# A change to a kernel

A Trainium2 kernel in raw Bass. Each change is traced through the code before it is run; then its result is given, and at the end why.

## The inputs

From the reference program:

~~~python
D_MODEL = 1024
BATCH = 1
SEQ = 256
DEPTH = 1
PLE_DIM = 256
D_POOL = 512
POOL_WINDOWS = (2, 4, 8, 16)
N_POOL_GROUPS = len(POOL_WINDOWS)
POOL_GROUP = D_POOL // N_POOL_GROUPS
D_ATTN = D_MODEL - D_POOL
N_HEADS = 8
HEAD_DIM = D_ATTN // N_HEADS
MOBA_BLOCK = 256
MOBA_TOPK = 3
Q_CHUNK = 32
NUM_BUCKETS = 32
MAX_DISTANCE = 128
D_FF = 2816
CONV_WIDTH = 3
EPS = 1e-6
D_IN = D_POOL + 3 * D_ATTN
DEPTH_2 = 2
CONV_WIDTH_2 = 512
CONV_K = 3
SWA_HEADS = 8
SWA_KV_HEADS = 2
SWA_HEAD_DIM = 64
WINDOW = 128
SWA_BLOCK = 128
GLA_HEADS = 4
GLA_DK = 64
GLA_DV = 128
GLA_GATE_RANK = 16
GLA_GATE_TAU = 16.0
GLA_CHUNK = 64
MLA_HEADS = 4
MLA_Q_RANK = 256
MLA_KV_RANK = 128
MLA_NOPE = 64
MLA_ROPE = 32
MLA_V = 128
MLA_BLOCK = 128
ROPE_THETA = 10000.0
D_FF_2 = ((-(-8 * D_MODEL // 3) + 255) // 256) * 256
ALPHA = (2.0 * DEPTH_2) ** 0.25
BETA = (8.0 * DEPTH_2) ** -0.25
LN_EPS = 1e-5
RMS_EPS = 1e-6
N_EVEN = (DEPTH_2 + 1) // 2
N_ODD = DEPTH_2 // 2
EVEN_IN = sum(EVEN_SPLITS)
def setup_inputs(seed=0):
    out = dict(first_inputs(seed))
    for name, value in second_inputs(seed + 1).items():
        if name != "x":
            out[name + "_2"] = value
    return out
def setup_inputs(seed=0):
    import zlib
    import numpy as np
    out = dict(_drawn_inputs(seed))
    spreads = {}
    factors = {'conv_b': 3.52,
     'ev_sinks_2': 8.0,
     'od_gla_w_gate_2': 3.902,
     'od_gla_b_gate_2': 8.0,
     'od_gla_norm_g_2': 8.0,
     'od_mla_q_norm_g_2': 8.0,
     'od_mla_kv_norm_g_2': 8.0}
    for name, (base, spread) in spreads.items():
        noise = np.random.default_rng([zlib.crc32(name.encode()), seed]).standard_normal(out[name].shape)
        drawn = base * np.exp(spread * noise) if base else spread * noise
        out[name] = __import__('jax').numpy.asarray(drawn.astype(out[name].dtype))
    for name, factor in factors.items():
        out[name] = (out[name] * factor).astype(out[name].dtype)
    return out
~~~

## The kernel

This version passes the check below. Parts that the changes do not touch are left out, as marked.

~~~python
from contextlib import ExitStack
import math
import numpy as np
import concourse.bass as bass
from concourse import mybir
F32 = mybir.dt.float32
F32R = mybir.dt.float32r
U8 = mybir.dt.uint8
ALU = mybir.AluOpType
ACT = mybir.ActivationFunctionType
AX_X = mybir.AxisListType.X
P = 128
SEQ = 256
D = 1024
NCH = D // P
# ... lines 16 to 20 left out
RMS_EPS, LN_EPS = 1e-6, 1e-5
BUCKETS, MAX_DISTANCE = 32, 128
# ... lines 23 to 39 left out
def centred(u):
# ... lines 41 to 68 left out
class Chain:
    def __init__(self, eng, sem):
        self.eng, self.sem, self.count = eng, sem, Cursor()
    def done(self, ins):
        self.count.n += 1
        return ins.then_inc(self.sem, 1)
    def settle(self):
        self.eng.wait_ge(self.sem, self.count.at())
def build(nc, d, out):
    with ExitStack() as ctx:
        def sb(name, shape, dt=F32):
            return ctx.enter_context(nc.sbuf_tensor(name, shape, dt))
# ... lines 81 to 94 left out
        sq = sb("sq", [P, NCH, SEQ])
        proj = sb("proj", [P, 16, SEQ])
        vtok = sb("vtok", [P, 2, 512])
        rinv = sb("rinv", [P, 512])
        tok_var = sb("tok_var", [P, 8])
        tok_rinv = sb("tok_rinv", [P, 8])
        tok_ffn = sb("tok_ffn", [P, 2])
        row_sq = sb("row_sq", [P, 4])
        row_var = sb("row_var", [P, 2])
# ... lines 104 to 109 stand in the diff
        row_mean = sb("row_mean", [P, SLOTS])
        shift_col = sb("shift_col", [P, 4])
# ... lines 112 to 115 left out
        mean_w = sb("mean_w", [P, 3, P])
# ... lines 117 to 125 left out
        ps = ctx.enter_context(nc.psum_tensor("ps", [P, 8, 512], F32))
# ... lines 127 to 146 left out
        gained = sq[:, :, :].rearrange("p a b -> p (a b)").rearrange("p (t n) -> p t n", t=2)
        result = y[:, :, :].rearrange("p a b -> p (a b)").rearrange("p (t n) -> p t n", t=2)
        wide = bias[:, :, :].rearrange("p a b -> p (a b)")
# ... lines 150 to 153 left out
        y_tok = y[:, :, :].rearrange("p a b -> p (a b)").rearrange("p (t n) -> p t n", t=2)
        gla_o = proj[:, 12:16, :].rearrange("p (a c) t -> p a (c t)", a=2)
# ... lines 156 to 162 stand in the diff
            level_done level_kept v_copied gla_out gla_sq gla_copied gla_normed gr_done
            mla_sq mla_normed rinv_ready mla_hi mla_split rope_done mla_evac
            shift_hi x_own x_scaled x_normed x_summed x_mean x_mean_copied x_centred vop_hi vop_lo
            act_step dve_step result_ready acc_done rinv_copied out_stored""".split()
        S = {n: sem(n) for n in names}
# ... lines 168 to 174 stand in the diff
        def chunk(b, c):
            return ps[:, b, c * SEQ:c * SEQ + SEQ]
        def acc(c):
            return chunk(c // 2, c % 2)
        def pair(t, i):
            return t[:, 2 * i:2 * i + 2, :]
# ... lines 181 to 199 left out
        def _(sp):
            sp.dma_start(vec[:], d["vec"]).then_inc(S["vec_loaded"], 16)
            sp.dma_start(pair(x, 0), pair(d["x"], 0)).then_inc(x_loaded[0], 16)
            sp.dma_start(raw[:, 0, :], d["stream"][0]).then_inc(raw_loaded[0], 16)
            for i in range(1, 4):
                sp.dma_start(pair(x, i), pair(d["x"], i)).then_inc(x_loaded[i], 16)
# ... lines 206 to 227 left out
        def _(pool):
            own = Chain(pool, S["x_own"])
            def chained(ins):
                own.done(ins)
                own.settle()
            def inverse_root(i):
                n = STATISTICS[i]
                pool.wait_ge(S["var_ready"], i + 1)
                m = pool.tensor_tensor(tok_rinv[:, 0:n], tok_var[:, 0:n], minus_half[:, 0:n], ALU.pow)
                m.then_inc(S["tok_rinv_ready"], 1)
# ... lines 238 to 241 left out
                                       ).then_inc(S["row_root_ready"], 1)
            pool.memset(mean_w[:, 0, :], 1.0 / D).then_inc(S["pool_const"], 1)
# ... lines 244 to 249 stand in the diff
            inverse_root(0)
            pool.wait_ge(S["table_copied"], 1)
            pool.dma_start(scratch.ap().rearrange("h (a b) -> h a b", a=2), table).then_inc(S["table_stored"], 16)
            pool.wait_ge(S["table_stored"], 16)
            pool.dma_start(bias[:, :, P:384], bass.AP(scratch, 0, [[1, P], [384, HEADS], [1, SEQ]])
                           ).then_inc(S["bias_loaded"], 16)
            pool.dma_start(bias[:, :, 0:P], bass.AP(scratch, P, [[1, P], [384, HEADS], [1, P]])
                           ).then_inc(S["bias_loaded"], 16)
            pool.wait_ge(S["late_loaded"], 16 * len(late_consts))
            pool.tensor_copy(gmask[:], gmask_f).then_inc(S["pool_const"], 1)
# ... lines 260 to 262 left out
            def sum_x(j=None):
# ... lines 264 to 267 left out
                pool.tensor_tensor(x_sum[:, 0, :], x_sum[:, 0, :], x_sum[:, 1, :], ALU.add).then_inc(S["x_summed"], 1)
# ... lines 269 to 273 left out
            def normed_x(gain, shift, layer, scaled, j):
                pool.wait_ge(S["rinv_copied"], scaled)
                for i in range(4):
                    chunk_passed(j + 2 + i)
                    own.done(pool.tensor_tensor(pair(sq, i), pair(y, i), over(rinv[:, 0:SEQ], 2), ALU.mult))
                own.settle()
                for c in range(NCH):
                    chunk_passed(j + 6 + c)
                    pool.tensor_scalar(x[:, c, :], sq[:, c, :], vcol(gain, layer * 8 + c),
                                       vcol(shift, layer * 8 + c), ALU.mult, ALU.add).then_inc(S["x_normed"], 1)
                norms[0] += 1
                pool.wait_ge(S["x_normed"], 8 * norms[0])
# ... lines 286 to 307 stand in the diff
        @block.tensor
        def _(pe):
# ... lines 310 to 320 left out
            def first_chunks(o, p, operand, hi=op_hi, lo=op_lo):
                slots = (unit.n % SLOTS, (unit.n + 1) % SLOTS)
                for part in (((0,), (1,)) if operand == 0 else ((0, 1),)):
                    pe.wait_ge(S["split_done"], unit.at(part[-1] + 1))
                    for k in range(NCH):
                        if k % 2 == 0:
                            pe.wait_ge(S["norm_hi"], 4 * operand + k // 2 + 1)
# ... lines 328 to 332 left out
                for k in range(NCH):
                    if k % 2 == 0:
                        pe.wait_ge(S["operand_ready"], 4 * operand + k // 2 + 1)
# ... lines 336 to 340 left out
            def out_chunk(o, hi=op_hi, lo=op_lo, half=None):
                s = take()
                for k in range(NCH) if half is None else range(4 * half, 4 * half + 4):
                    w = slice(k * P, k * P + P)
                    m = three(o, w_hi[:, s, w], w_lo[:, s, w], hi[:, k, :], lo[:, k, :], k == 0, k == NCH - 1)
                if half != 0:
                    given(m)
            def row_chunk(xh, xl, first, last, half=None):
                s = take()
                for t in range(2) if half is None else (half,):
                    a, b = xh[:, t * P:t * P + P], xl[:, t * P:t * P + P]
                    for f in range(2):
# ... lines 353 to 355 left out
                        m = pe.matmul(bank(2 * t + f), b, w_hi[:, s, n], start=False, stop=last,
                                      skip_group_check=True)
# ... lines 358 to 386 left out
            def in_chunk(xh, xl, first, last, by_bank=True, half=None, base=0):
                s = take()
                for c in range(NCH) if half is None else range(4 * half, 4 * half + 4):
                    w = slice(c * P, c * P + P)
                    m = three(chunk(base + c // 2, c % 2), w_hi[:, s, w], w_lo[:, s, w], xh, xl, first and c % 2 == 0, last,
                              skip_group_check=True)
# ... lines 393 to 408 left out
            def mean_of_x(o):
# ... lines 410 to 412 left out
                pe.matmul(o, mean_w[:, 0, :], x_sum[:, 0, :], start=True, stop=True).then_inc(S["x_mean"], 1)
# ... lines 414 to 417 left out
            def token_means(b, cols):
                parts = [(col, w, src) for col, w, chunks in cols for src in chunks]
                for i, (col, w, src) in enumerate(parts):
                    src = src() if callable(src) else src
                    for t in range(2):
                        m = pe.matmul(ps[:, b, col + t:col + t + 1], src[:, t * P:t * P + P], mean_w[:, w, 0:1],
# ... lines 424 to 435 stand in the diff
                pe.wait_ge(S["tok_rinv_ready"], spreads[0])
                for i, (col, b, at) in enumerate(places):
# ... lines 438 to 444 stand in the diff
                        pe.wait_ge(S["x_centred"], 12 + c // 2 + 1)
                    for t in range(2):
                        pe.matmul(ps[:, 2 * t + c // 4, c % 4 * P:c % 4 * P + P], x[:, c, t * P:t * P + P], alpha_ident[:],
                                  start=False, stop=False, skip_group_check=True)
            def feed_forward(operand, free, scaled, shifted=True, final=False):
                hi, lo, n = (op_hi_wide, op_lo_wide, SEQ + 2) if shifted else (op_hi, op_lo, SEQ)
                def up(c):
                    out_chunk(bank(4 + 2 * c, 0, n), hi, lo)
                    out_chunk(bank(5 + 2 * c, 0, n), hi, lo)
                def down(c, j, first=False, last=False):
                    pe.wait_ge(S["h_ready"], j)
# ... lines 456 to 465 stand in the diff
                down(0, j + 1, first=True)
# ... lines 467 to 514 left out
            def pair_values(g, v):
# ... lines 516 to 521 left out
                for e in range(2):
                    m = pe.matmul(ps[rows[e], 7, 384:512], v(e, 1), t[:, e, SEQ:384], start=False, stop=True,
                                  skip_group_check=True)
# ... lines 525 to 528 left out
            def mix_filler(c, mixed, half=None):
                pe.wait_ge(S["mix_ready"], mixed)
                in_chunk(mix_hi[:, c, :], mix_lo[:, c, :], c == 0, c == 7, half=half)
            for c in range(12):
                if c >= 4:
                    pe.wait_ge(S["evac"], EV_IN + c - 3)
                if c == 0:
                    first_chunks(chunk(0, 0), chunk(1, 0), 0)
                elif c > 1:
                    out_chunk(chunk(c % 4, 0))
# ... lines 539 to 549 stand in the diff
                pair_values(p, lambda e, t: vtok[:, t, p * P + e * 64:p * P + e * 64 + 64])
            for i in range(4):
                if i == 3:
                    pe.wait_ge(S["evac"], EV_IN + 12)
                    moba_scores(0)
                token_unit(512, op_hi, op_lo, 2 * i, 2, i == 3, banks=(6, 7))
                if i == 1:
                    pe.wait_ge(S["late_loaded"], 16 * len(late_consts))
                    pe.wait_ge(S["pooled"], 1)
                    pe.wait_ge(S["evac"], EV_IN + 10)
# ... lines 560 to 564 left out
            pe.wait_ge(S["evac"], EV_IN + 14)
# ... lines 566 to 590 left out
            pe.wait_ge(S["x_ready"], 8)
# ... lines 592 to 598 left out
            for c in range(18):
                if c >= 4:
                    pe.wait_ge(S["evac"], EV_EVEN + c - 3)
# ... lines 602 to 614 left out
            pe.wait_ge(S["evac"], EV_EVEN + 17)
            swa_scores(0)
            pe.wait_ge(S["evac"], EV_EVEN + 18)
# ... lines 618 to 624 left out
            pe.wait_ge(S["evac"], EV_EVEN + 19)
# ... lines 626 to 656 left out
            def diagonal():
                pe.wait_ge(S["evac"], EV_ODD + 5)
# ... lines 659 to 680 left out
            raw_operand = (op_hi_wide, op_lo_wide)
            for c in range(10):
                if c >= 3:
                    pe.wait_ge(S["evac"], EV_ODD + c - 2)
                if c == 0:
                    pe.wait_ge(S["z_ready"], 8)
# ... lines 687 to 695 stand in the diff
                    m.then_inc(S["gate_z"], 1)
                if c > 2:
                    out_chunk(bank(c % 3, 0, SEQ + 2), *raw_operand)
# ... lines 699 to 707 left out
            pe.wait_ge(S["evac"], EV_ODD + 9)
# ... lines 709 to 718 left out
            pe.wait_ge(S["evac"], EV_ODD + 10)
# ... lines 720 to 762 left out
            def mla_values(p):
# ... lines 764 to 766 left out
                for e in range(2):
                    h = 2 * p + e
                    pe.matmul(bank(4 + e, 0, SEQ), mv[:, 0, h * P:h * P + P], t[:, e, 0:SEQ], start=True, stop=False,
                              skip_group_check=True)
                    m = pe.matmul(bank(4 + e, P, P), mv[:, 1, h * P:h * P + P], t[:, e, SEQ:384], start=False, stop=True,
                                  skip_group_check=True)
# ... lines 773 to 800 left out
        def _(act):
# ... lines 802 to 817 left out
            def step(ahead=True):
                if ahead:
                    split_hi()
                unit.n += 1
# ... lines 822 to 827 left out
                else:
                    unit_done()
# ... lines 830 to 835 stand in the diff
                    act.activation(pair(sq, b), bank2(b), ACT.Square, scale=D ** -0.5, accum_out=row_sq[:, b:b + 1]
                                   ).then_inc(S["row_sq_ready"], 1)
# ... lines 838 to 841 left out
            def operand_piece(dst, src, ready, i):
                act.wait_ge(S[ready], seen[ready] + i + 1)
                act.activation(pair(dst, i), pair(src, i), ACT.Copy).then_inc(S["norm_hi"], 1)
            def operand_hi(src, ready, gain=None):
                for i in range(4):
                    if gain is None:
                        operand_piece(mix_hi, src, ready, i)
                    else:
                        act.wait_ge(S[ready], seen[ready] + i + 1)
                        for c in (2 * i, 2 * i + 1):
                            m = act.activation(op_hi[:, c, :], src[:, c, :], ACT.Copy, scale=vcol(gain, c))
                        m.then_inc(S["norm_hi"], 1)
# ... lines 854 to 859 stand in the diff
                accs[0] += 3
                act.wait_ge(S["units_done"], unit.at(-2))
                act.activation(op_hi_wide[:, :, SEQ:], vcol(shift, layer * 8, 8).unsqueeze(2).to_broadcast([P, NCH, 2]),
                               ACT.Copy).then_inc(S["shift_hi"], 1)
                for i in range(4):
                    act.wait_ge(S["z_ready"], ln[0] * 4 + i + 1)
                    for c in (2 * i, 2 * i + 1):
                        m = act.activation(op_hi[:, c, :], y[:, c, :], ACT.Copy, scale=vcol(gain, layer * 8 + c))
# ... lines 868 to 873 stand in the diff
                act.wait_ge(S["x_mean"], n)
                act.activation(x_mean_sb, chunk(b, 0), ACT.Copy).then_inc(S["x_mean_copied"], 1)
            def copy_out(dst, src, func=ACT.Copy, scale=1.0):
                act.activation(dst, src, func, scale=scale).then_inc(S["evac"], 1)
            def pair_exp(g, sink):
# ... lines 879 to 882 left out
                for b, cols in enumerate((slice(0, P), slice(P, 384))):
                    for e in range(2):
                        i = 2 * b + e
                        m = act.activation(pair_logit[:, r, e, cols], pair_logit[:, r, e, cols], ACT.Exp,
                                           bias=pair_stat[:, r, i:i + 1], accum_out=pair_stat[:, r, 4 + i:5 + i])
# ... lines 888 to 911 left out
            def feed_forward(convolve, late=0, mean=0):
                j0 = hidden.n
# ... lines 914 to 919 stand in the diff
                    else:
                        m = act.activation(gate[:, c, :], gate_n[:, c, :], ACT.Silu, bias=shift_col[:, c:c + 1])
# ... lines 922 to 952 left out
            act.wait_ge(S["pool_const"], 1)
            own.done(act.activation(first[:], mean_w[:, 0, 0:1], ACT.Copy))
            act.wait_ge(S["vec_loaded"], 16)
            for i in range(4):
# ... lines 957 to 959 left out
                m.then_inc(S["norm_hi"], 1)
                if i == 0:
                    split_hi()
            for _ in range(3):
# ... lines 964 to 977 stand in the diff
            row_squares()
            scaled_row(0)
            operand_hi(x, "x_ready", gain="g_ffn_pre")
# ... lines 981 to 985 left out
            operand_hi(x, "x_ready")
            step()
            step()
            for c in range(NCH):
                step()
                unit_done()
                act.activation(sq[:, c, :], chunk(c % 4, 0), ACT.Sigmoid).then_inc(S["sig_done"], 1)
# ... lines 993 to 1010 left out
            def fade(i):
                act.wait_ge(S["span_done"], i)
                if i > 2:
                    act.wait_ge(S["faded"], i - 2)
# ... lines 1015 to 1020 stand in the diff
                    own.settle()
                    own.done(act.activation(soft, soft, ACT.Exp, scale=-1.0))
                    own.settle()
                    act.activation(soft, soft, ACT.Ln, bias=1.0).then_inc(S["softplus_done"], 1)
                if c == 4:
                    for i in range(4):
                        act.wait_ge(S["x_scaled"], i + 1)
                        for k in (2 * i, 2 * i + 1):
                            act.activation(x[:, k, :], sq[:, k, :], ACT.Identity, bias=vcol("ln_ffn_b", k),
# ... lines 1030 to 1036 left out
                if c == 7:
                    for i in range(4):
                        act.wait_ge(S["x_normed"], 8 + 2 * i + 2)
                        act.activation(pair(mix_hi, i), pair(x, i), ACT.Copy).then_inc(S["vop_hi"], 1)
                if c == 8:
                    act.wait_ge(S["evac"], EV_ODD + 8)
                    own.done(act.activation(sq[:, 4:6, :], proj[:, 0:2, :], ACT.Square))
                    act.activation(sq[:, 6, :], proj[:, 3, :], ACT.Square).then_inc(S["mla_sq"], 1)
# ... lines 1045 to 1063 left out
            act.wait_ge(S["evac"], EV_ODD + 10)
# ... lines 1065 to 1068 left out
            for a in range(2):
                act.activation(pair(sq, a), bank2(2 + a), ACT.Square).then_inc(S["gla_sq"], 1)
# ... lines 1071 to 1073 left out
            for i in range(2):
                step()
                unit_done()
                act.activation(proj[:, 10 + i, :], chunk(7 - i, 0), ACT.Silu).then_inc(S["gr_done"], 1)
# ... lines 1078 to 1105 left out
        def _(dve):
            own = Chain(dve, S["dve_step"])
            unit, split, stats, hidden, head_count, ln = (Cursor() for _ in range(6))
# ... lines 1109 to 1119 left out
            def step(ahead=True):
                if ahead:
                    split_lo()
                unit.n += 1
            def unit_done():
                dve.wait_ge(S["units_done"], unit.at())
            def chained(ins):
                own.done(ins)
                own.settle()
# ... lines 1129 to 1134 left out
            accs = [0]
            def sum_squares(half):
# ... lines 1137 to 1152 stand in the diff
            def lo_piece(i, src, hi=op_hi, lo=op_lo):
                hi_n[0] += 1
                dve.wait_ge(S["norm_hi"], hi_n[0])
                if callable(src):
                    for c in (2 * i, 2 * i + 1):
                        m = src(c)
                else:
                    m = dve.tensor_tensor(pair(lo, i), pair(src, i), fp(pair(hi, i)), ALU.subtract)
                m.then_inc(S["operand_ready"], 1)
            def post_norm(n, gain, eps, operand=None):
                def variance(t):
                    dve.wait_ge(S["row_sq_ready"], 4 * n + 2 * t + 2)
                    dve.tensor_scalar(row_var[:, t:t + 1], row_sq[:, 2 * t:2 * t + 1], row_sq[:, 2 * t + 1:2 * t + 2],
                                      eps(t), ALU.add, ALU.add).then_inc(S["row_var_ready"], 1)
# ... lines 1167 to 1176 left out
                for i in range(4):
# ... lines 1178 to 1180 left out
                    m.then_inc(S["x_ready"], 1)
# ... lines 1182 to 1192 left out
            def last_layer_norm(n):
                def piece(v, t, f):
                    return v[:, t, f * 512:f * 512 + 512]
                def variance(t):
                    dve.wait_ge(S["row_sq_ready"], 4 * n + 2 * t + 2)
                    dve.tensor_scalar(row_var[:, t:t + 1], row_sq[:, 2 * t:2 * t + 1], row_sq[:, 2 * t + 1:2 * t + 2],
                                      LN_EPS, ALU.add, ALU.add).then_inc(S["row_var_ready"], 1)
# ... lines 1200 to 1221 left out
            def layer_norm(gain, shift, layer):
# ... lines 1223 to 1229 left out
                for b in range(4):
                    acc_complete(b)
                    dve.scalar_tensor_tensor(pair(y, b), pair(x, b), ALPHA, bank2(b), ALU.mult, ALU.add
                                             ).then_inc(S["z_ready"], 1)
# ... lines 1234 to 1240 left out
            def put_mix(c, n, src, to_hi=mix_hi, to_lo=mix_lo):
                hi, lo = to_hi[:, c:c + n, :], to_lo[:, c:c + n, :]
                chained(dve.tensor_copy(hi, src))
                dve.tensor_tensor(lo, src, fp(hi), ALU.subtract).then_inc(S["mix_ready"], n)
# ... lines 1245 to 1285 left out
            def pair_mix(g, turned):
                dve.wait_ge(S["pair_summed"], g + 1)
                c = 4 + g % 4
                hi, lo = (v[:, c, :].rearrange("p (t k) -> p t k", t=2) for v in (mix_hi, mix_lo))
                src = ps[:, 6:8, 384:512][:, :, ::-1] if turned else ps[:, 6:8, 384:512]
                chained(dve.tensor_copy(hi, src))
                dve.tensor_tensor(lo, src, fp(hi), ALU.subtract).then_inc(S["mix_ready"], 1)
            def pair_attention(g, tile, turned, sink=False):
# ... lines 1294 to 1308 left out
                step()
# ... lines 1310 to 1319 stand in the diff
                dve.wait_ge(S["p_hi_done"], 1)
                dve.tensor_tensor(p_lo[:], pt[:], fp(p_hi[:]), ALU.subtract).then_inc(S["p_split"], 1)
            def feed_forward(convolve, late=0, deferred=False):
                j0 = hidden.n
                def wcol(at, j):
                    return vec[:, bass.ds(j + (VEC["conv_w"] + at), 1)] if not isinstance(j, int) else \
                        vec[:, j + VEC["conv_w"] + at:j + VEC["conv_w"] + at + 1]
# ... lines 1327 to 1337 stand in the diff
                                step(ahead=False)
                        else:
                            step(ahead=not (late and isinstance(j, int) and j == NFF - 1))
                        if part == 0:
                            unit_done()
                            g = gate_n[:, c, :]
                            if convolve:
                                chained(dve.tensor_tensor(g, chunk(4 + 2 * c, 0), rinv[:, 0:SEQ], ALU.mult))
                                chained(dve.tensor_scalar(conv[:, c, :], g, wcol(2 * NFF, j), wcol(3 * NFF, j),
                                                          ALU.mult, ALU.add))
                                chained(dve.scalar_tensor_tensor(conv[:, c, 1:], g[:, 0:SEQ - 1], wcol(NFF, j),
                                                                 conv[:, c, 1:], ALU.mult, ALU.add))
                                dve.scalar_tensor_tensor(conv[:, c, 2:], g[:, 0:SEQ - 2], wcol(0, j), conv[:, c, 2:],
                                                         ALU.mult, ALU.add).then_inc(S["conv_done"], 1)
# ... lines 1352 to 1356 left out
                    if convolve:
                        dve.wait_ge(S["gate_act"], j + (j0 + 1))
                        chained(dve.tensor_tensor(h_fp[:, c, :], gate[:, c, :], chunk(5 + 2 * c, 0), ALU.mult))
                    else:
                        chained(dve.tensor_tensor(conv[:, c, :], chunk(5 + 2 * c, 0), rinv[:, 0:SEQ], ALU.mult))
                        dve.wait_ge(S["gate_act"], j + (j0 + 1))
                        chained(dve.scalar_tensor_tensor(h_fp[:, c, :], conv[:, c, :], bank(5 + 2 * c, SEQ, 1),
                                                         gate[:, c, :], ALU.add, ALU.mult))
                    chained(dve.tensor_copy(h_hi[:, c, :], h_fp[:, c, :]))
                    dve.tensor_tensor(h_lo[:, c, :], h_fp[:, c, :], fp(h_hi[:, c, :]), ALU.subtract
# ... lines 1367 to 1375 stand in the diff
                    split_p()
                step()
# ... lines 1378 to 1380 left out
                turns, per = NFF // 2 - 3, 8 + 2 * convolve
# ... lines 1382 to 1399 left out
            for i in range(4):
                hi_n[0] += 1
                dve.wait_ge(S["norm_hi"], hi_n[0])
# ... lines 1403 to 1405 left out
                m.then_inc(S["operand_ready"], 1)
# ... lines 1407 to 1410 left out
            sum_squares(0)
            sum_squares(1)
# ... lines 1413 to 1424 stand in the diff
                                           (proj[:, c, :], chunk(c % 4, 0), rinv[:, 0:SEQ]))
                    dve.scalar_tensor_tensor(q_out[:, :, ::-1], q_in, DH ** -0.5, q_rinv, ALU.mult, ALU.mult
                                             ).then_inc(S["evac"], 1)
                elif c < 12:
                    unit_done()
                    dve.tensor_tensor(u_pad[:, c, 16:] if c < 4 else proj[:, c, :], chunk(c % 4, 0), rinv[:, 0:SEQ],
# ... lines 1431 to 1436 stand in the diff
                if c == 6:
                    chained(dve.tensor_tensor(pad_b[:, 2:4, 4:n], pad_c[:, 2:4, 4:n], pad_c[:, 2:4, 0:n - 4], ALU.add))
                    chained(dve.tensor_tensor(pad_c[:, 3, 8:n], pad_b[:, 3, 8:n], pad_b[:, 3, 0:n - 8], ALU.add))
                if c == 7:
                    sums = [pad_b, pad_c, pad_b, pad_c]
                    for g in range(4):
                        own.done(dve.scalar_tensor_tensor(proj[:, g, :], sums[g][:, g, 16:], 0.5 ** (g + 1),
                                                          u_pad[:, g, 16:], ALU.mult, ALU.subtract))
                    own.settle()
# ... lines 1446 to 1450 left out
                if c == 14:
                    dve.wait_ge(S["pool_mixed"], 1)
                    for g in range(4):
                        src = chunk(g // 2, g % 2)
# ... lines 1455 to 1466 left out
            for c in range(NCH):
# ... lines 1468 to 1471 left out
                if c % 2:
                    m.then_inc(S["x_ready"], 1)
# ... lines 1474 to 1476 left out
            for c in range(18):
                step()
                if c == 12:
                    dve.wait_ge(S["evac"], EV_EVEN + 12)
# ... lines 1481 to 1531 left out
            turned_k = y[lo_q, 0:3, :]
# ... lines 1533 to 1543 stand in the diff
                    chained(dve.tensor_tensor(dst, chunk(b, 0), rinv[:, 0:SEQ], ALU.mult))
                    m = dve.tensor_scalar(dst, dst, bank(b, SEQ, 1), 0.125 if c in (1, 2) else 1.0, ALU.add, ALU.mult)
                    if c == 0:
                        chained(m)
                        m = dve.memset(proj[32:33, 2, :], 1.0)
                else:
                    own.done(dve.tensor_tensor(dst, chunk(b, 0), rinv[:, 0:SEQ], ALU.mult))
                    m = dve.tensor_copy(shift_col[:, c - 8:c - 7], bank(b, SEQ, 1))
                m.then_inc(S["evac"], 1)
# ... lines 1553 to 1570 left out
                if c == 8:
                    own.done(dve.tensor_tensor(turned_k[:, 0, :], proj[lo_q, 2, :], cos, ALU.mult))
                    chained(dve.tensor_tensor(turned_k[:, 1, :], proj[hi_q, 2, :], sin, ALU.mult))
                    chained(dve.tensor_tensor(turned_k[:, 2, :], turned_k[:, 0, :], turned_k[:, 1, :], ALU.add))
                    own.done(dve.tensor_copy(mk[lo_q, :, :], over(turned_k[:, 2, :], 4)))
            step()
            hand_statistic(1, RMS_EPS)
            faded_pair(6)
# ... lines 1579 to 1585 stand in the diff
                own.done(dve.scalar_tensor_tensor(y[:, j, :], proj[:, j, :], vcol("q_g", j), rinv[:, 0:SEQ],
                                                  ALU.mult, ALU.mult))
            dve.scalar_tensor_tensor(y[:, 2, :], proj[:, 3, :], vcol("kv_g", 0), rinv[:, SEQ:512],
# ... lines 1589 to 1609 left out
            own.settle()
            dve.tensor_tensor(mq[lo_q, :, :], mq[lo_q, :, :], turned, ALU.add).then_inc(S["rope_done"], 1)
            step()
            hand_statistic(4, RMS_EPS)
            step()
            def gla_gate(a):
                dve.wait_ge(S["gr_done"], 2 + 2 * a)
# ... lines 1617 to 1623 stand in the diff
                                         ).then_inc(S["gla_normed"], 1)
            dve.wait_ge(S["gla_normed"], 2)
# ... lines 1626 to 1705 left out
def constants():
# ... lines 1707 to 1709 left out
    half = BUCKETS // 2
# ... lines 1711 to 1766 left out
~~~

## The check

Each version is built for the chip and then run in the instruction-level simulator with its race detector on. The run must end, and the outputs must be finite and agree with the reference within bounds. A version can fail by a data race, a semaphore race, a deadlock, NaN or inf, wrong values, a read of memory that it has not written, or a refusal by the build. The simulator fills memory that was never written with NaN and refuses most reads of bytes that still belong to an earlier tile.

## Change 1, to the kernel above

~~~diff
--- before.py
+++ after.py
@@ -104,6 +104,8 @@
         row_root = sb("row_root", [P, 2])
         first = sb("first", [P, 1])
         minus_half = sb("minus_half", [P, 8])
+        eps_col = sb("eps_col", [P, 2])
+        root_warm = sb("root_warm", [P, 1])
         bias = sb("bias", [P, HEADS, 384])
         pair_stat = sb("pair_stat", [P, 2, 16])
         work = sb("work", [P, 17, SEQ])
@@ -156,7 +158,7 @@
         names = """vec_loaded consts_loaded late_loaded pool_const table_ready table_copied table_stored bias_loaded
             pair_scored pair_read pair_shift pair_exp pair_scaled pair_turned pair_copied pair_summed v_turned
             split_hi_done split_done units_done sq_ready sq_summed mean_done
-            stat_done var_ready tok_rinv_ready spread_done x_ready norm_hi operand_ready z_ready centred evac
+            stat_done square_mean_done std_ready var_ready tok_rinv_ready spread_done x_ready norm_hi operand_ready z_ready centred evac
             row_sq_ready row_var_ready alpha_ready last_loaded row_root_ready rows_dve rows_act rows_turned
             pooled pool_mixed mix_ready conv_done gate_act h_ready scaled
             p_hi_done p_split sig_done gate_z softplus_done gate_summed span_done fade faded faded_cleared
@@ -168,7 +170,7 @@
         raw_loaded = [sem(f"raw_loaded_{s}") for s in range(SLOTS)]
         EV_IN, EV_EVEN, EV_ODD = 0, 14, 14 + 19
         x_loaded = [sem(f"x_loaded_{i}") for i in range(4)]
-        STATISTICS = (2, 2, 2, 2, 4, 8, 2)
+        STATISTICS = (2, 4, 8)
         x_mean_sb = x_sum[:, 1, :]
         def bank(b, a=0, n=512):
             return ps[:, b, a:a + n]
@@ -244,6 +246,8 @@
             pool.memset(mean_w[:, 1, :], 1.0 / 256).then_inc(S["pool_const"], 1)
             pool.memset(mean_w[:, 2, :], 1.0 / 128).then_inc(S["pool_const"], 1)
             pool.memset(minus_half[:], -0.5).then_inc(S["pool_const"], 1)
+            pool.memset(eps_col[:, 0:1], RMS_EPS).then_inc(S["pool_const"], 1)
+            pool.memset(eps_col[:, 1:2], LN_EPS).then_inc(S["pool_const"], 1)
             pool.memset(pad_b[:, :, 0:16], 0.0).then_inc(S["pool_const"], 1)
             pool.memset(pad_c[:, :, 0:16], 0.0).then_inc(S["pool_const"], 1)
             pool.memset(u_pad[:, :, 0:16], 0.0).then_inc(S["pool_const"], 1)
@@ -286,22 +290,18 @@
                 sum_x(j + 14)
             norms = [0]
             row_roots(0)
-            inverse_root(1)
             row_roots(1)
             pool.wait_ge(S["operand_ready"], 16)
             sum_x()
             centre_x(1)
-            inverse_root(2)
             normed_x("ln_mix_g", "ln_mix_b", 0, 2, NFF)
             centre_x(2)
             pool.memset(faded[0], 0.0).then_inc(S["faded_cleared"], 1)
-            inverse_root(3)
             norms[0] += 1
-            inverse_root(4)
+            inverse_root(1)
             pool.wait_ge(S["vop_lo"], 4)
             centre_x(3)
-            inverse_root(5)
-            inverse_root(6)
+            inverse_root(2)
             normed_x("ln_mix_g", "ln_mix_b", 1, 4, 2 * NFF)
             centre_x(4)
             row_roots(2)
@@ -424,12 +424,10 @@
                                       start=i + t == 0, stop=i + 1 == len(parts), skip_group_check=True)
                 m.then_inc(S["stat_done"], 1)
             def square_mean(b):
-                def src(c):
-                    if c % 4 == 0:
-                        sums[0] += 1
-                        pe.wait_ge(S["sq_summed"], sums[0])
-                    return sq[:, c, :]
-                token_means(b, [(0, 0, [lambda c=c: src(c) for c in (0, 1, 4)])])
+                sums[0] += 1
+                pe.wait_ge(S["sq_summed"], sums[0])
+                pe.matmul(chunk(b, 0), mean_w[:, 0, :], sq[:, 0, :], start=True, stop=True, skip_group_check=True
+                          ).then_inc(S["square_mean_done"], 1)
             sums = [0]
             def spread(places):
                 spreads[0] += 1
@@ -438,7 +436,7 @@
                     m = pe.matmul(bank(b, at, P), tok_rinv[:, col:col + 1].to_broadcast([P, P]), ident[:],
                                   start=True, stop=True)
                 m.then_inc(S["spread_done"], 1)
-            spreads = [0]
+            spreads = [1]
             def add_residual():
                 for c in range(NCH):
                     if c % 2 == 0:
@@ -456,10 +454,11 @@
                     (in_chunk if shifted and not final else row_chunk)(h_hi[:, c, :], h_lo[:, c, :], first, last)
                 j = hidden.n
                 first_chunks(bank(4, 0, n), bank(5, 0, n), operand, hi, lo)
+                out_chunk(bank(6, 0, n), hi, lo, half=0)
                 pe.wait_ge(S[free[0]], free[1])
                 square_mean(0)
-                out_chunk(bank(6, 0, n), hi, lo, half=0)
-                spread([(0, 0, SEQ), (1, 0, SEQ + P)])
+                if not shifted:
+                    token_means(1, [(0, 0, [sq[:, 0, :]])])
                 out_chunk(bank(6, 0, n), hi, lo, half=1)
                 out_chunk(bank(7, 0, n), hi, lo)
                 pe.wait_ge(S["rinv_copied"], scaled)
@@ -539,11 +538,10 @@
                 if c == 0:
                     pe.wait_ge(S["pool_const"], 4)
                     square_mean(6)
+                    token_means(5, [(0, 0, [sq[:, 0, :]])])
                     pe.wait_ge(S["consts_loaded"], 16 * len(consts))
                     pe.matmul(ps[0:HEADS, 7, 0:384], rel[:], strip, start=True, stop=True
                               ).then_inc(S["table_ready"], 1)
-                if c == 2:
-                    spread([(0, 6, SEQ), (1, 6, SEQ + P)])
             def moba_scores(p):
                 pair_scores(p, lambda e: proj[e * 64:e * 64 + 64, 4 + p, :], lambda e: proj[e * 64:e * 64 + 64, 8 + p, :])
             def moba_values(p):
@@ -687,9 +685,7 @@
                     first_chunks(bank(0, 0, SEQ + 2), bank(1, 0, SEQ + 2), 5, *raw_operand)
                     square_mean(6)
                 if c == 2:
-                    out_chunk(bank(2, 0, SEQ + 2), *raw_operand, half=0)
-                    spread([(0, 6, SEQ), (1, 6, SEQ + P)])
-                    out_chunk(bank(2, 0, SEQ + 2), *raw_operand, half=1)
+                    out_chunk(bank(2, 0, SEQ + 2), *raw_operand)
                 if c == 3:
                     for t in range(2):
                         m = pe.matmul(bank(7, t * SEQ, SEQ), proj[0:33, 2, t * P:t * P + P], w_gate[:, 0:256], start=True, stop=True)
@@ -830,6 +826,14 @@
             accs = [0]
             def squares(i, src):
                 act.activation(pair(sq, i), src, ACT.Square).then_inc(S["sq_ready"], 1)
+            def load_root():
+                act.activation(root_warm[:], eps_col[:, 0:1], ACT.Sqrt)
+            def take_root(b, eps):
+                roots[0] += 1
+                act.wait_ge(S["square_mean_done"], roots[0])
+                act.activation(rinv[:, SEQ:512], chunk(b, 0), ACT.Sqrt, bias=eps_col[:, eps:eps + 1]
+                               ).then_inc(S["std_ready"], 1)
+            roots = [0]
             def row_squares():
                 for b in range(4):
                     acc_complete(b)
@@ -854,6 +858,7 @@
                 if gain is not None:
                     for i in range(4):
                         squares(i, pair(src, i))
+                    load_root()
                 seen[ready] += 4
             seen = {"x_ready": 0}
             def normed_operand(gain, shift, layer):
@@ -868,6 +873,7 @@
                     m.then_inc(S["norm_hi"], 1)
                 for i in range(4):
                     squares(i, pair(y, i))
+                load_root()
                 ln[0] += 1
             ln = [0]
             def copy_mean(n, b=6):
@@ -914,6 +920,8 @@
                 def hidden_chunk(c, j):
                     for part in range(2):
                         step(ahead=not (late and isinstance(j, int) and j == NFF - 1))
+                        if part == 0 and isinstance(j, int) and j == 0:
+                            take_root(0, 0 if convolve else 1)
                     act.wait_ge(S["conv_done"], j + (j0 + 1))
                     if convolve:
                         m = act.activation(gate[:, c, :], conv[:, c, :], ACT.Gelu_apprx_tanh)
@@ -964,14 +972,19 @@
                 split_hi()
             for i in range(4):
                 squares(i, pair(x, i))
+            act.wait_ge(S["pool_const"], 6)
+            load_root()
             for c in range(16):
                 step()
+                if c == 0:
+                    take_root(6, 0)
                 if c == 6:
                     for name, ap in late_consts:
                         act.dma_start(ap, d[name]).then_inc(S["late_loaded"], 16)
             v_units = unit.n
             def moba_values_ready():
                 act.wait_ge(S["units_done"], v_units)
+                act.wait_ge(S["tok_rinv_ready"], 1)
                 for t in range(2):
                     copy_out(vtok[:, t, :], bank(6 + t), scale=tok_rinv[:, t:t + 1])
             pair_attention(0, moba_values_ready)
@@ -1015,6 +1028,8 @@
                 act.activation(gee[:, i % 2, :], bank(6 + i % 2), ACT.Exp, scale=1.0 / GLA_TAU).then_inc(S["fade"], 1)
             for c in range(10):
                 step()
+                if c == 0:
+                    take_root(6, 1)
                 if c == 3:
                     act.wait_ge(S["gate_z"], 1)
                     own.done(act.activation(soft, bank(7), ACT.Abs))
@@ -1137,16 +1152,16 @@
                 i = 2 * half
                 sq_seen[0] += 2
                 dve.wait_ge(S["sq_ready"], sq_seen[0])
-                m = dve.tensor_tensor(pair(sq, i), pair(sq, i), pair(sq, i + 1), ALU.add)
+                own.done(dve.tensor_tensor(pair(sq, i), pair(sq, i), pair(sq, i + 1), ALU.add))
                 if half:
-                    chained(m)
-                    m = dve.tensor_tensor(sq[:, 4, :], sq[:, 4, :], sq[:, 5, :], ALU.add)
-                m.then_inc(S["sq_summed"], 1)
+                    own.settle()
+                    chained(dve.tensor_tensor(pair(sq, 0), pair(sq, 0), pair(sq, 2), ALU.add))
+                    dve.tensor_tensor(sq[:, 0, :], sq[:, 0, :], sq[:, 1, :], ALU.add).then_inc(S["sq_summed"], 1)
             sq_seen = [0]
             def hand_statistic(b, eps):
                 n = STATISTICS[stats.n]
                 stats.n += 1
-                dve.wait_ge(S["stat_done"], stats.n)
+                dve.wait_ge(S["stat_done"], stats.n + (stats.n > 1))
                 if stats.n > 1:
                     dve.wait_ge(S["tok_rinv_ready"], stats.n - 1)
                 dve.tensor_scalar(tok_var[:, 0:n], bank(b, 0, n), eps, None, ALU.add).then_inc(S["var_ready"], 1)
@@ -1310,10 +1325,10 @@
                 pair_mix(g + 3, turned)
                 step()
                 step()
-            def copy_rinv(b):
+            def invert_root():
                 rinvs[0] += 1
-                dve.wait_ge(S["spread_done"], stats.n)
-                dve.tensor_copy(rinv[:, 0:SEQ], chunk(b, 1)).then_inc(S["rinv_copied"], 1)
+                dve.wait_ge(S["std_ready"], rinvs[0] + 1)
+                dve.reciprocal(rinv[:, 0:SEQ], rinv[:, SEQ:512]).then_inc(S["rinv_copied"], 1)
                 dve.wait_ge(S["rinv_copied"], rinvs[0])
             rinvs = [0]
             def split_p():
@@ -1327,11 +1342,11 @@
                 def hidden_chunk(c, j):
                     begins = isinstance(j, int) and j == 0
                     if begins:
-                        eps = RMS_EPS if convolve else LN_EPS
-                        hand_statistic(0, eps)
-                        dve.wait_ge(S["tok_rinv_ready"], stats.n)
                         step()
-                        copy_rinv(0)
+                        invert_root()
+                        if convolve:
+                            dve.wait_ge(S["stat_done"], 2)
+                            dve.tensor_scalar(tok_ffn[:], bank(1, 0, 2), RMS_EPS, RMS_EPS, ALU.add, ALU.mult)
                     for part in range(2):
                         if begins:
                             if part:
@@ -1367,9 +1382,6 @@
                                       ).then_inc(S["h_ready"], 1)
                     if begins:
                         split_lo()
-                        if convolve:
-                            dve.wait_ge(S["var_ready"], stats.n)
-                            own.done(dve.tensor_scalar(tok_ffn[:], tok_var[:, 0:2], eps, None, ALU.mult))
                 hidden_chunk(0, 0)
                 hidden_chunk(1, 1)
                 if convolve:
@@ -1413,12 +1425,12 @@
             for c in range(16):
                 step()
                 if c == 0:
-                    hand_statistic(6, RMS_EPS)
+                    hand_statistic(5, RMS_EPS)
                     dve.wait_ge(S["table_ready"], 1)
                     dve.tensor_copy(table, ps[0:HEADS, 7, 0:384].rearrange("h (a b) -> h a b", a=2)
                                     ).then_inc(S["table_copied"], 1)
-                    dve.wait_ge(S["spread_done"], 1)
-                    chained(dve.tensor_copy(rinv[:, 0:SEQ], chunk(6, 1)))
+                    dve.wait_ge(S["std_ready"], 1)
+                    chained(dve.reciprocal(rinv[:, 0:SEQ], rinv[:, SEQ:512]))
                 if 4 <= c < 8:
                     unit_done()
                     q_out, q_in, q_rinv = (v.rearrange("p (t k) -> p t k", t=2) for v in
@@ -1431,6 +1443,7 @@
                                       ALU.mult).then_inc(S["evac"], 1)
                 if c == 5:
                     dve.wait_ge(S["evac"], EV_IN + 4)
+                    dve.wait_ge(S["pool_const"], 9)
                     n = 16 + SEQ
                     chained(dve.tensor_tensor(pad_b[:, :, 1:n], u_pad[:, :, 1:n], u_pad[:, :, 0:n - 1], ALU.add))
                     chained(dve.tensor_tensor(pad_c[:, 1:4, 2:n], pad_b[:, 1:4, 2:n], pad_b[:, 1:4, 0:n - 2], ALU.add))
@@ -1533,11 +1546,8 @@
             places = (2, 6, 7, 4, 5, 0, 1, 3, 8, 9)
             for c in range(10):
                 if c == 0:
-                    hand_statistic(6, LN_EPS)
-                    dve.wait_ge(S["tok_rinv_ready"], stats.n)
-                step()
-                if c == 0:
-                    copy_rinv(6)
+                    invert_root()
+                step()
                 unit_done()
                 dst, b = proj[:, places[c], :], c % 3
                 if c < 8:
@@ -1579,7 +1589,7 @@
             keep(5)
             step()
             faded_pair(7)
-            dve.wait_ge(S["spread_done"], stats.n)
+            dve.wait_ge(S["spread_done"], stats.n - 1)
             dve.tensor_copy(rinv[:], bank(1)).then_inc(S["rinv_ready"], 1)
             dve.wait_ge(S["rinv_ready"], 1)
             for j in range(2):
@@ -1617,7 +1627,7 @@
                 o, gr = gla_o[:, a, :], proj[:, 8 + 2 * a:10 + 2 * a, :].rearrange("p c t -> p (c t)")
                 chained(dve.tensor_tensor(o, o, gr, ALU.mult))
                 put_mix(2 * a, 2, o.rearrange("p (c t) -> p c t", c=2), op_hi, op_lo)
-            dve.wait_ge(S["spread_done"], stats.n)
+            dve.wait_ge(S["spread_done"], stats.n - 1)
             dve.wait_ge(S["gla_copied"], 1)
             for a in range(2):
                 dve.scalar_tensor_tensor(gla_o[:, a, :], gla_o[:, a, :], vcol("gla_g", 0), bank(2 + a), ALU.mult, ALU.mult
~~~

### Trace

1. Hunks in order.
- New SBUF `eps_col` [P,2] and `root_warm` [P,1].
- New semaphores `square_mean_done` and `std_ready`.
- `STATISTICS` goes from seven entries to (2, 4, 8).
- Pool: two `eps_col` memsets are inserted as pool_const 5 and 6.
- Pool: seven `inverse_root` calls become three.
- PE: `square_mean` becomes one 256-column matmul, `spreads` starts at 1, the FFN head is reordered, `token_means` goes to bank 1 (FFN) and bank 5 (start), and three spreads go.
- ACT: `load_root`, `take_root`, their calls, and a tok_rinv_ready wait.
- DVE: `sum_squares` folds to chunk 0, `hand_statistic` waits differently, `invert_root` replaces `copy_rinv`, tok_ffn comes from bank 1, a pool_const 9 wait appears, and spread waits use `stats.n - 1`.

2. Arithmetic. Half 0 adds chunks 2,3 into 0,1. Half 1 adds 6,7 into 4,5, settles both, adds `pair(sq, 2)` (chunks 4,5) into 0,1 with `chained`, then adds sq[1] to sq[0] and raises sq_summed. sq[0] then holds all eight chunks. The stationary operand `mean_w[:, 0, :]` is 1/D everywhere, so chunk(b,0) holds the token mean on all 128 partitions. Sqrt(mean + eps) and `reciprocal` give what the power -0.5 gave. Epsilon column 0 is RMS and 1 is LN. Calls are (6,0), (0,0) with convolve, (0,1) without, and (6,1) for the odd layer. These match the old constants.

3. Does the accuracy of Sqrt matter? The Trainium skill's ScalarE page reports sqrt off by at most 58 ULP as measured, despite a loose budget. That is a few parts in a million. Operands are legal: ACT reads PSUM fp32 with an SBUF [P,1] bias, and DVE works in SBUF.

4. pool_const. The order is mean_w 1,2,3, minus_half 4, eps 5,6, pad_b 7, pad_c 8, u_pad 9, gmask 10. PE waits for 4, ACT for 1 and then 6 before `load_root`, and DVE for 9 before reading the pads at c == 5. DVE writes only `u_pad[:, c, 16:]` before that, disjoint from columns 0:16. This replaces the order that the removed spread wait carried. gmask was increment 8 and is now 10; no printed line waits on 8, and lines holding its consumer are left out, so an unseen constant remains a risk.

5. stat_done. Start gives 1. The unshifted FFN gives 2. The two later printed statistics give 3 and 4. `hand_statistic` waits `stats.n + (stats.n > 1)`: 1, 3, 4. tok_ffn waits 2. tok_rinv_ready reaches 1, 2, 3; the second and third statistics wait for 1 and 2. `spreads` starts at 1, so the first remaining spread waits for 2 and the next for 3. spread_done reaches 1 and 2; DVE waits 2-1 and 3-1. The counts agree.

6. Root counters. square_mean_done and `roots` go 1 to 5: start, FFN, even FFN, odd start, odd FFN. DVE takes std_ready 1 directly at start, then `rinvs[0] + 1` gives 2 to 5. rinv_copied gives 1 to 4, so Pool's `normed_x` waits of 2 and 4 keep their meaning.

7. Can ACT block PE in the FFN? PE now runs first_chunks (units u, u+1) and half of u+2 before `square_mean(0)`. ACT does one `step()` and then waits. Startup prints one `split_hi` and then a loop of three more, so its splits run ahead; DVE also steps once before `invert_root`. Previously DVE blocked on the spread, which also stood behind u+2's first half, with the same single DVE step taken. A DVE low half needs the ACT high half, so u+2 high is available too. Slot reuse inside `split_hi` is in left-out lines, but with four units ahead the slot it needs is one PE has finished by the end of first_chunks. No cycle shows.

8. Odd start: DVE runs `invert_root()` before `step()`. PE reaches `square_mean(6)` straight after first_chunks. The old code also blocked DVE on the statistic before its step. ACT steps and then takes the root, and PE's path needs nothing from that. At c == 0 of the start, DVE steps first and the same order holds.

9. PSUM. At the start ACT reads bank 6 while PE writes 5, 7 and 0 to 3. Bank 6 is rewritten by `token_unit`, after PE waits on evac. The first evac follows the DVE reciprocal, which follows std_ready. DVE's read of bank 5 precedes the same evac. In the odd loop, c == 3 waits EV_ODD + 1, again after `invert_root`, before banks 6 and 7 serve the gates.

10. FFN bank 0: ACT reads it, then std_ready, DVE, rinv_copied, and `pe.wait_ge(S["rinv_copied"], scaled)` before `down`. Bank 1 is different, since DVE reads it after rinv_copied. Does `down(0, j + 1, first=True)` overtake? `down` waits for h_ready, raised by a DVE instruction behind the tok_ffn read and several chained ones. It cannot.

11. Is bank 1 free when `token_means(1, ...)` writes? sq_summed and all operand_ready pieces derive from the complete x after the post norm, whose PSUM reads precede it. first_chunks also waits on all pieces. Bank 6's half chunk now precedes the `free` wait; its previous attention readers feed mix_ready, and the mean copy raises x_mean_copied, both waited by PE before the accumulators finish.

12. tok_ffn lost its `own.done`. Its reader is the next post norm's epsilon on DVE. A same-engine read needs a semaphore, and the `chained` operations following at once supply one on a later DVE instruction; the queue is strict FIFO. The value (m + eps) * eps is unchanged.

13. rinv and tok_rinv reuse. ACT writes `rinv[:, SEQ:512]` while DVE could still read the old half. The previous reciprocal, and the MLA read, both precede evac, mix or h_ready results that PE needs before the next square mean. Pool's read of rinv in `normed_x` precedes x_summed, x_mean and x_centred, hence the z values DVE must form before the odd root. ACT's read of tok_rinv for vtok has the new `tok_rinv_ready` 1 wait; Pool's next write comes a layer later, after evac and PE.

14. sq reuse: `token_means` in the unshifted FFN reads sq[0] after square_mean_done fires, but no Pool `normed_x` runs in that FFN. The next ACT write to sq, `row_squares`, waits for accumulators PE issues later. root_warm is written repeatedly by ACT alone, with waits on results of its later work between.

15. Weighing: every printed counter, bank and buffer closes. The riskiest new access is DVE's bank 1 read after rinv_copied, closed by `pe.wait_ge(S["h_ready"], j)`. The remaining doubt is unseen absolute waits on pool_const or tok_rinv_ready. The forecast is a pass.

Verdict before the run: it passes the check (chance of passing: 82 in 100).

### Result

The version passed the check. It also gave the right result on a Trainium2 chip.

## Why change 1 passed

A near version failed with a data race:

~~~text
RaceCondition: Single-core race (core 0)
READ(tok_rinv) without proper synchronization with prior op WRITE(tok_rinv) which is Pool instruction #15, but this READ is only synchronized with Pool instructions through #13.
Prior Instruction I-154 :  PL TensorTensor wait:S[var_ready]>=1 out=[dt.float32@tok_rinv_set:[[8, 128], [1, 2]]] in=[dt.float32@tok_var_set:[[8, 128], [1, 2]], dt.float32@minus_half_set:[[8, 128], [1, 2]]] op=AluOpType.pow  update:S[tok_rinv_ready]++1
[cut]
~~~

From that version to this one:

~~~diff
--- before.py
+++ after.py
@@ -985,4 +985,5 @@
             def moba_values_ready():
                 act.wait_ge(S["units_done"], v_units)
+                act.wait_ge(S["tok_rinv_ready"], 1)
                 for t in range(2):
                     copy_out(vtok[:, t, :], bank(6 + t), scale=tok_rinv[:, t:t + 1])
~~~

The easiest place to break is ACT's read of `tok_rinv` in `moba_values_ready`. Pool first writes it in `inverse_root(0)` and raises `tok_rinv_ready`. In the passing kernel before the change, PE ran `spread([(0, 6, SEQ), (1, 6, SEQ + P)])` at `c == 2`, behind `pe.wait_ge(S["tok_rinv_ready"], spreads[0])` with value 1. ACT's `act.wait_ge(S["units_done"], v_units)` counts units PE finished after that, so it carried Pool's write with it. DVE's wait on `spread_done` also covered it.

The change removes that spread. The new root path goes PE, ACT, DVE and never passes through Pool's power, so `units_done` no longer implies the write. `act.wait_ge(S["tok_rinv_ready"], 1)` restores the order directly.

The near version lacks only that line. Its message names the write, I-154, Pool instruction #15, which updates `tok_rinv_ready`, and says the read is synchronized only through #13. The reader is not printed, but the added wait is the only difference, and it stands on ACT directly before the `copy_out` with `scale=tok_rinv[:, t:t + 1]`.

The deciding rule, from the message, is that a read needs a synchronization chain reaching the writing instruction. The Trainium skill's overview agrees that engines are ordered only through semaphores.

The trace in hindsight. The forecast was right. Step 13 closed the real risk with the new `tok_rinv_ready` wait of 1. It did not say that the removed spread at `c == 2` had carried that order, and step 15 ranked DVE's bank 1 read as riskier.

Recounted: `stat_done` waits 1, 3, 4 and 2 for `tok_ffn`; roots 1 to 5; `rinv_copied` 1 to 4; `pool_const` up to 10. 

Steps 7 and 11 lean partly on left-out code, slot reuse and attention readers, and step 14's `root_warm` claim is a guess. The simulator pass settles the doubt about unseen `pool_const` and `tok_rinv_ready` waits for the check.

To carry over. When a change removes a matmul whose wait on another engine's result also ordered later readers, list every remaining reader of that result and find for each a wait that still reaches the write.
